# A change to a kernel

A Trainium2 kernel in raw Bass. Each change is traced through the code before it is run; then its result is given, and at the end why.

## The inputs

From the reference program:

~~~python
D_MODEL = 1024
BATCH = 1
SEQ = 256
DEPTH = 2
DEC_BATCH = 8
DEC_SEQ = 1
PAST_LEN = 2048
PAGE_SIZE = 128
N_HEADS = 4
HEAD_DIM = 64
GROUP_W = N_HEADS * HEAD_DIM
A_Q_LORA = 256
A_KV_LORA = 128
A_NOPE = 64
A_ROPE = 32
A_V = HEAD_DIM
ROPE_THETA = 10000.0
B_PATTERNS = ((128, 1), (512, 4), (2048, 16))
B_WIN_MAX = 2048
C_DK = HEAD_DIM
C_DV = HEAD_DIM
D_DK = 128
D_DV = HEAD_DIM
CHUNK = 64
Q_BLOCK = 128
D_FF = 2816
EPS = 1e-6
NEG_BIG = -1e30
MLA_SCALE = 1.0 / math.sqrt(A_NOPE + A_ROPE)
B_SCALE = 1.0 / math.sqrt(HEAD_DIM)
IN_WIDTHS = (A_Q_LORA, A_KV_LORA, A_ROPE,
             GROUP_W, GROUP_W, GROUP_W,
             N_HEADS * C_DK, N_HEADS * C_DK, N_HEADS * C_DV, N_HEADS, N_HEADS, N_HEADS * C_DV,
             N_HEADS * D_DK, N_HEADS * D_DK, N_HEADS * D_DV, N_HEADS * D_DV)
N_IN = sum(IN_WIDTHS)
kernel_name = 'hybrid_mla_dilated_mlstm_hgrn2_step'
~~~

The reference program's inputs, by name, type and shape:

~~~text
x_prompt: float32 [1, 256, 1024]
x_sample: float32 [8, 1, 1024]
cache_mla_latent: float32 [2, 160, 128, 128]
cache_mla_krope: float32 [2, 160, 128, 32]
cache_swa_k: float32 [2, 8, 2048, 4, 64]
cache_swa_v: float32 [2, 8, 2048, 4, 64]
state_mlstm_C: float32 [2, 8, 4, 64, 64]
state_mlstm_n: float32 [2, 8, 4, 64]
state_mlstm_m: float32 [2, 8, 4]
state_hgrn_S: float32 [2, 8, 4, 128, 64]
page_table: int32 [8, 16]
g_ffn1: float32 [2, 1024]
w1_gate: float32 [2, 1024, 2816]
w1_up: float32 [2, 1024, 2816]
w1_down: float32 [2, 2816, 1024]
g_mix: float32 [2, 1024]
w_in: float32 [2, 1024, 3752]
a_gq: float32 [2, 256]
a_wuq: float32 [2, 256, 384]
a_gqn: float32 [2, 64]
a_gqr: float32 [2, 32]
a_gkv: float32 [2, 128]
a_gkr: float32 [2, 32]
a_wukv: float32 [2, 128, 512]
a_gkn: float32 [2, 64]
b_gq: float32 [2, 64]
b_gk: float32 [2, 64]
c_bi: float32 [2, 4]
c_bf: float32 [2, 4]
c_gout: float32 [2, 256]
d_lb_logits: float32 [2, 512]
d_gout: float32 [2, 256]
w_out: float32 [2, 1024, 1024]
g_ffn2: float32 [2, 1024]
w2_gate: float32 [2, 1024, 2816]
w2_up: float32 [2, 1024, 2816]
w2_down: float32 [2, 2816, 1024]
~~~

## The kernel

This version passes the check below. Parts that the changes do not touch are left out, as marked.

~~~python
import concourse.bass as bass
from concourse import mybir
from contextlib import ExitStack
D_MODEL, SEQ, DEPTH, DEC, PAST, PAGE = 1024, 256, 2, 8, 2048, 128
H, HD, GW = 4, 64, 256
QL, KVL, NOPE, ROPE, DK = 256, 128, 64, 32, 128
D_FF, EPS = 2816, 1e-6
PATTERNS = ((128, 1), (512, 4), (2048, 16))
P = 128
NT = SEQ + DEC
KC = D_MODEL // P
FT = D_FF // P
BLK = 3
ROWS = (P, P, DEC)
QKW = NOPE + ROPE
PAGES = PAST // PAGE
NPAT = len(PATTERNS)
# ... lines 18 to 25 left out
SLABS = [(0, W_B, CQ), (BQ, 2 * GW, BQ), (BV, GW, BV), (MQ, 2 * GW, MQ), (MV, GW + 2 * H, MV),
# ... lines 27 to 32 left out
RING = 3
# ... lines 34 to 51 left out
K_SIN = K_COS + BLK * ROPE // 2
K_N = K_SIN + BLK * ROPE // 2
X_MQ, X_MK, X_MV, X_DI, X_CO, X_DG, X_QD, X_F, X_K, X_I, X_LF = 0, 64, 128, 192, 256, 320, 384, 512, 640, 768, 769
X_N = 770
A_SCALE, B_SCALE, M_SCALE, D_SCALE = (NOPE + ROPE) ** -0.5, HD ** -0.5, HD ** -0.5, DK ** -0.5
# ... lines 57 to 63 stand in the diff
N_SCRATCH = 11
CREDIT = 2
OUT_CREDIT = 3
RMAX = bass.bass_isa.ReduceOp.max
def tickets():
    out = []
    for n, (_, _, col) in enumerate(SLABS):
# ... lines 71 to 79 left out
def build(nc, t):
    f32 = mybir.dt.float32
    ACT, ALU, AX = mybir.ActivationFunctionType, mybir.AluOpType, mybir.AxisListType
    MUL, ADD, SUB, MAX, MIN = ALU.mult, ALU.add, ALU.subtract, ALU.max, ALU.min
    ctx = ExitStack()
    with ctx:
# ... lines 86 to 88 left out
        def sem(name):
            if name not in made:
                made[name] = ctx.enter_context(nc.semaphore(name))
            return made[name]
# ... lines 93 to 96 left out
        TM = sb("TM", [P, BLK, TMW])
# ... lines 98 to 116 left out
        sg = sb("sg", [P, 2, NT])
        st = sb("st", [P, 3 * 12])
        rs = sb("rs", [P, 3 * 12])
        rp = sb("rp", [P, 4, BLK * H * ROPE // 2])
# ... lines 121 to 135 left out
        sst = sb("sst", [P, 10])
        decs = sb("decs", [P, 5, (PAGES + 1) * H])
        SB = sb("SB", [P, DEC, NPAT, H])
        jq = sb("jq", [P, 2 * 16 + 3 * 32])
        nst = sb("nst", [P, 16])
        red = sb("red", [P, 2 * HD + 1])
# ... lines 142 to 144 left out
        U = sb("U", [P, 8968])
        def cut(buf, at, *shape):
            n = 1
            for d in shape:
                n *= d
            v = buf[:, at:at + n]
            if len(shape) == 1:
                return v
            names = "abcd"[:len(shape)]
            return v.rearrange("p (" + " ".join(names) + ") -> p " + " ".join(names), **dict(zip(names[1:], shape[1:])))
        actf = act_T[:, :, :].rearrange("p f t -> p (f t)")
# ... lines 156 to 160 left out
        S = cut(U, 4096, H, 3 * P)
# ... lines 162 to 185 left out
        SM = cut(U, 7168, 3, H, DK)
        sqo = cut(U, 3072, 2, 2 * H, HD)
        QD = cut(actf, 0, H, NT)
        FD = cut(actf, H * NT, H, NT)
        KD = cut(actf, 2 * H * NT, H, NT)
        E1 = cut(actf, 3 * H * NT, H, NT)
        D1 = cut(actf, 4 * H * NT, H, NT)
        E1g = cut(actf, 3 * H * NT, BLK, 2 * GW)
        E1v = cut(actf, 3 * H * NT, H, SEQ)
# ... lines 195 to 207 stand in the diff
        Qbc = cut(U, 6144, DEC, GW)
        SI = cut(U, 8192, X_N)
        KB = cut(hf, 0, K_SLOTS, NPAT, GW)
        qm = cut(hf, 0, DEC, GW)
        prod = cut(actf, 3072, NPAT, GW)
        dtmp = bsum[:, 0:2, :, :].rearrange("p a b h -> p a (b h)")
        lsum = mxs[:, 0, :]
        STC = cut(actf, 0, 16, HD)
        STD = cut(actf, 1024, 32, HD)
        OUTER = cut(actf, 3072, 32, HD)
        ps = [ctx.enter_context(nc.psum_tensor(f"bank{i}", [P, 512], f32)) for i in range(8)]
        def bank(i, rows, *shape):
            return cut(ps[i], 0, *shape)[0:rows]
        ident = cst[:, K_ID:K_ID + P]
        Lmask = cut(cst, K_LV, len(LEVELS) - 1, P)
# ... lines 223 to 236 stand in the diff
            eng.wait_ge(loaded[n % RING], (l * (LAYER_SLABS // RING) + more + (n // RING + 1)) * 32)
        def settled(eng):
            eng.sem_inc(sem("settled"), 1)
        block = ctx.enter_context(nc.Block())
        @block.sync
        def _(sp):
            sp.dma_start(pages[:, :], t["page_table"]).then_inc(sem("page_table_loaded"), 16)
            for b in range(2):
                sp.dma_start(xin[:, b, :], t["x_prompt"][0, b * P:(b + 1) * P, :]).then_inc(sem("x_loaded"), 16)
            sp.dma_start(xin[0:DEC, 2, :], t["x_sample"].rearrange("b s d -> (b s) d")).then_inc(sem("x_loaded"), 16)
            for dst, name in ((cst, "constants"), (gcols, "g_col"), (lbx, "lb_col"), (cbias, "c_bias")):
                sp.dma_start(dst[:], t[name]).then_inc(sem("constants_loaded"), 16)
            def ffn(l, f, n0):
                gate, up, down = (t[f"w{f + 1}_{x}"][bass.ds(l, 1)].rearrange("a (c p) n -> p (a c) n", p=P)
                                  for x in ("gate", "up", "down"))
                def gate_up(j, n):
                    dst = ring[:, n % RING, :].rearrange("p (g c n) -> p g c n", g=2, c=KC)
                    sp.dma_start(dst[:, 0], gate[:, :, bass.ds(j * (2 * P), 2 * P)]).then_inc(loaded[n % RING], 16)
                    sp.dma_start(dst[:, 1], up[:, :, bass.ds(j * (2 * P), 2 * P)]).then_inc(loaded[n % RING], 16)
                def down_tile(m, n):
                    dst = ring[:, n % RING, 0:FT * P].rearrange("p (c n) -> p c n", c=FT)
# ... lines 258 to 261 left out
                for j in range(RING):
                    if f == 0:
                        sp.wait_ge(sem("stream_out"), outs + j - 2)
                    else:
                        sp.wait_ge(sem("stream_out"), outs - KC + (OUT_SLABS[j][0] + OUT_SLABS[j][1]))
                    gate_up(j, n0 + j)
                with sp.Fori(1, NG // RING) as i:
                    for r in range(RING):
                        sp.wait_ge(sem("gate_up_out"), tiles + i * (2 * RING) + (2 * r + 2 - 2 * RING))
                        gate_up(i * RING + r, n0 + r)
                for j in range(NG // RING * RING, NG):
                    sp.wait_ge(sem("gate_up_out"), tiles + 2 * (j - RING + 1))
                    gate_up(j, n0 + j)
                for m in range(ND):
                    if m < RING:
                        sp.wait_ge(sem("gate_up_out"), tiles + 2 * (NG + m - RING + 1))
                    else:
                        sp.wait_ge(sem("stream_out"), outs + (m - RING + 1))
                    down_tile(m, n0 + NG + m)
            with sp.Fori(0, DEPTH) as l:
                ffn(l, 0, 0)
                w_in = t["w_in"][bass.ds(l, 1)].rearrange("a (c p) n -> p (a c) n", p=P)
                w_out = t["w_out"][bass.ds(l, 1)].rearrange("a (c p) n -> p (a c) n", p=P)
                def halves(src, c, w, n):
                    dst = ring[:, n % RING, 0:KC * w].rearrange("p (c n) -> p c n", c=KC)
# ... lines 287 to 294 stand in the diff
                sp.wait_ge(sem("page_table_loaded"), 16)
                for i, (c, w, _) in enumerate(SLABS):
                    if i < RING:
                        sp.wait_ge(sem("stream_out"), l * (3 * KC) + (KC - RING + i + 1 + OUT_CREDIT))
                    else:
                        sp.wait_ge(sem("w_in_out"), l * NTK + ends[i - RING])
                    halves(w_in, c, w, FFN_SLABS + i)
# ... lines 302 to 331 stand in the diff
            sp.dma_start(t["y_sample"].rearrange("b s d -> (b s) d"), xin[0:DEC, 2, :]).then_inc(sem("y_stored"), 16)
            sp.wait_ge(sem("y_stored"), 32)
        @block.gpsimd
        def _(pool):
# ... lines 336 to 339 left out
            def shift(l, f):
                n = (PAST - 1) * GW
                for b in range(DEC // 2):
                    pool.wait_ge(sem("ffn_tiles"), l * (2 * FT) + (f * FT + 5 * b + 1 + CREDIT))
                    for x in ("k", "v"):
                        src = t[f"cache_swa_{x}"][bass.ds(l, 1)].rearrange("a b t w -> (a b) (t w)")
                        dst = t[f"s_swa_{x}"][bass.ds(l, 1)].rearrange("a b t w -> (a b) (t w)")
                        i = f * (DEC // 2) + b
# ... lines 348 to 353 stand in the diff
                pool.dma_start(wuq[:, :, :], t["a_wuq"][bass.ds(l, 1)].rearrange("a (c p) n -> p (a c) n", p=P))\
                    .then_inc(sem("small_loaded"), 16)
                pool.dma_start(wukv[:, :, :], t["a_wukv"][bass.ds(l, 1)].rearrange("a p (h n) -> p (a h) n", h=H))\
# ... lines 357 to 359 left out
                for name, c, w in (("mla_latent", CKV, KVL), ("mla_krope", CKR, ROPE), ("swa_k", BK, GW), ("swa_v", BV, GW)):
                    pool.dma_start(t["p_" + name][bass.ds(l, 1)].rearrange("a (b p) w -> p (a b) w", p=P),
                                   TM[:, 0:2, c:c + w]).then_inc(sem("rows_stored"), 16)
                    dst = t["s_" + name][bass.ds(l, 1)]
                    if name[0:3] == "mla":
                        dst = dst.rearrange("a b w -> (a b) w")
                    else:
                        dst = dst[:, :, PAST - 1:PAST, :].rearrange("a b t w -> (a b) (t w)")
                    pool.dma_start(dst, TM[0:DEC, 2, c:c + w]).then_inc(sem("rows_stored"), 16)
                pool.wait_ge(sem("mlstm_state"), l + 1)
                pool.dma_start(t["p_mlstm_C"][bass.ds(l, 1)].rearrange("a h k v -> k (a h) v"), CGS[0:HD, :, 0:HD])\
                    .then_inc(sem("prompt_states_stored"), 16)
                pool.dma_start(t["p_mlstm_n"][bass.ds(l, 1)].rearrange("a h k -> k (a h)").unsqueeze(2),
                               CGS[0:HD, :, HD:HD + 1], allow_slow_non_contiguous=True).then_inc(sem("prompt_states_stored"), 16)
                pool.dma_start(t["p_mlstm_m"][bass.ds(l, 1)].rearrange("a (h o) -> (a h) o", o=1),
                               CG[0:H, 7, SEQ - 1:SEQ]).then_inc(sem("prompt_states_stored"), 16)
                pool.wait_ge(sem("hgrn_state"), l + 1)
                pool.dma_start(t["p_hgrn_S"][bass.ds(l, 1)].rearrange("a h k v -> k (a h) v"), DGS)\
                    .then_inc(sem("prompt_states_stored"), 16)
                scr = t["scratch"][bass.ds(l, 1)].rearrange("a b h x -> (a b) h x")
                for g in range(4):
                    pool.dma_start(scr[:, :, g * HD:(g + 1) * HD],
                                   TM[0:DEC, 2, MQ + g * GW:MQ + (g + 1) * GW].rearrange("b (h d) -> b h d", h=H))\
                        .then_inc(sem("scratch_stored"), 16)
                for x, c in ((X_CO, GATE), (X_DG, GATE + GW)):
                    pool.dma_start(scr[:, :, x:x + HD], TM[0:DEC, 2, c:c + GW].rearrange("b (h d) -> b h d", h=H))\
                        .then_inc(sem("scratch_stored"), 16)
                for g in range(3):
                    pool.dma_start(scr[:, :, X_QD + g * DK:X_QD + (g + 1) * DK], SM[0:DEC, g])\
                        .then_inc(sem("scratch_stored"), 16)
                for g in range(2):
                    pool.dma_start(scr[:, :, X_I + g:X_I + g + 1], gTs[:, g, :].unsqueeze(2), allow_slow_non_contiguous=True)\
                        .then_inc(sem("scratch_stored"), 16)
                def rotary_keys(b):
                    kropes = t["cache_mla_krope"][bass.ds(l, 1)].rearrange("a g p c -> p (a g) c")
# ... lines 395 to 401 stand in the diff
                pool.wait_ge(sem("prompt_states_stored"), (l + 1) * 16 * N_PSTATE)
# ... lines 403 to 424 stand in the diff
                    pool.dma_start(t["s_mlstm_C"][bass.ds(l, 1)].rearrange(
                        "a b h k v -> (a b h) k v")[:, 16 * j:16 * j + 16, :], STC[rows]).then_inc(sem("sample_states_stored"), 16)
                    pool.dma_start(t["s_mlstm_n"][bass.ds(l, 1)].rearrange(
                        "a b h k -> (a b h) k")[:, 16 * j:16 * j + 16], nst[rows]).then_inc(sem("sample_states_stored"), 16)
                    pool.dma_start(t["s_hgrn_S"][bass.ds(l, 1)].rearrange(
# ... lines 430 to 435 stand in the diff
                    .then_inc(sem("window_max_all"), 1)
                pool.wait_ge(sem("mixer_done"), l + 1)
# ... lines 438 to 440 left out
            pool.wait_ge(sem("prompt_states_stored"), DEPTH * N_PSTATE * 16)
            pool.wait_ge(sem("sample_states_stored"), DEPTH * N_SSTATE * 16)
        @block.scalar
        def _(act):
# ... lines 445 to 447 left out
            act.activation(lbs[:, :, 0:H], lbs[:, :, H:2 * H], ACT.Exp).then_inc(sem("lb_exp"), 1)
# ... lines 449 to 465 left out
            def copy_out(l, first, last):
                for k in range(first, last):
                    n, kind, i = TICKETS[k]
                    act.wait_ge(sem("w_in_out"), l * NTK + (k + 1))
                    if kind == "rows":
                        w = GW if n == 4 else SLABS[n][1]
                        dst, src = TM[0:ROWS[i], i, SLABS[n][2]:SLABS[n][2] + w], bank(k % 4, ROWS[i], w)
                    elif kind == "gate":
                        dst, src = sg[0:H, i, :], bank(k % 4, H, NT)
                    else:
                        dst, src = (QD if n == 6 else FD)[:, i, :], bank(k % 4, P, NT)
# ... lines 477 to 483 left out
            with act.Fori(0, DEPTH) as l:
# ... lines 485 to 521 left out
                for j in range(4):
                    rows = slice(32 * j, 32 * j + 32)
# ... lines 524 to 558 left out
                act.activation(D1[:, :, :], QD[:, :, :], ACT.Exp, scale=-1.0).then_inc(sem("dgates_exp"), 1)
                act.wait_ge(sem("forget_ready"), l + 1)
                act.activation(D1[:, :, :], FD[:, :, :], ACT.Ln).then_inc(sem("forget_log"), 1)
                for i, half in enumerate(LEVELS):
                    act.wait_ge(sem("level_diff"), l * len(LEVELS) + (i + 1))
                    if half > 1:
                        dv, ev = (v.rearrange("p h (n r s) -> p (h n) r s", r=2, s=half) for v in (D1v, E1v))
                        act.activation(ev[:, :, 0, :], dv[:, :, 0, :], ACT.Exp, scale=-1.0)
                        act.activation(ev[:, :, 1, :], dv[:, :, 1, :], ACT.Exp).then_inc(sem("level_exp"), 1)
                    else:
                        act.activation(E1v, D1v, ACT.Exp)
                        act.activation(E2[:, :, :], D1v, ACT.Exp, scale=-1.0).then_inc(sem("level_exp"), 1)
# ... lines 571 to 579 left out
                last.then_inc(sem("end_copied"), 1)
                act.wait_ge(sem("squares3"), l + 1)
                inverse_roots(rs, st, [(0, 16, HD)]).then_inc(sem("roots3"), 1)
# ... lines 583 to 588 stand in the diff
                copy_pages(0, 0)
                for b in range(DEC):
                    for c in range(4):
# ... lines 592 to 595 left out
                        if c == 2:
                            act.wait_ge(sem("kr_turned"), l * DEC + (b + 1))
                            act.copy(krT, bank(2, P, 4 * P)).then_inc(sem("kr_copied"), 1)
                        for g in range(4 * c, 4 * c + 4):
                            n = (l * DEC + b) * PAGES + g
                            act.wait_ge(sem("page_out"), n + 1)
                            act.activation(SQ[:, g % 4, :], bank(4 + g % 4, P, GW), ACT.Square).then_inc(sem("page_squared"), 1)
                    act.wait_ge(sem("page_taken"), (l * DEC + b + 1) * PAGES)
# ... lines 604 to 609 stand in the diff
                last.then_inc(sem("oA_copied"), 1)
                for i in range(4):
                    act.wait_ge(sem("q_spread"), l * 4 + (i + 1))
                    last = act.copy(Qbc[:, 2 * i:2 * i + 2, :], bank(i, P, 2, GW))
                last.then_inc(sem("q_spread_copied"), 1)
# ... lines 615 to 622 stand in the diff
                for g in range(2):
                    for h in range(H):
                        src = cut(ps[4 + g], 0, DEC, H)[0:HD, :, h]
                        last = act.copy(o_T[HD * (h % 2):HD * (h % 2) + HD, 4 + 2 * g + h // 2, SEQ:NT], src)
                last.then_inc(sem("states_copied"), 1)
                act.wait_ge(sem("window_shifted_max"), l + 1)
# ... lines 629 to 635 stand in the diff
                for g in range(2):
                    i = 2 * b + g
# ... lines 638 to 640 left out
        def _(dve):
            dve.memset(sqx[:, :], 0.0).then_inc(sem("ffn_tiles"), CREDIT)
            dve.memset(ssum[:, :], 0.0).then_inc(sem("stream_added"), CREDIT)
            dve.memset(sst[:, :], 0.0).then_inc(sem("stream_out"), OUT_CREDIT)
# ... lines 645 to 647 left out
            dve.tensor_tensor(lbs[:, :, H:2 * H], lbx[:, :, :], rep(lbt[:, 0, :], 1, DEPTH), SUB).then_inc(sem("lb_shifted"), 1)
# ... lines 649 to 673 left out
                                             MUL, MUL).then_inc(sem("h_ready"), 1)
# ... lines 675 to 791 left out
                    .then_inc(sem("qk_final"), 1)
# ... lines 793 to 820 left out
                dve.tensor_tensor(CG[r, 7, T], CG[r, 5, T], CG[r, 3, T], ADD).then_inc(sem("mgates_ready"), 1)
# ... lines 822 to 939 left out
                dve.tensor_tensor(ctxT[:, :, SEQ + b], t1, t0, MUL).then_inc(sem("ctx_done"), 1)
            def latent_samples(l):
                for b in range(DEC):
                    for g in range(PAGES):
                        n = (l * DEC + b) * PAGES + g
                        dve.wait_ge(sem("page_squared"), n + 1)
# ... lines 946 to 961 left out
                    dve.tensor_tensor(lmx[:, 2, :], lmx[:, 1, :], new, MAX)
                    dve.drain()
                    dve.tensor_tensor(SA[:, K:], new, lmx[:, 2, :], SUB)
                    sv = SA[:, 0:K].rearrange("p (g h) -> p g h", h=H)
                    dve.tensor_tensor(sv, sv, rep(lmx[:, 2, :], 1, PAGES), SUB).then_inc(sem("latent_shifted"), 1)
# ... lines 967 to 972 stand in the diff
                dve.tensor_tensor(qm[s], rep(TM[s, 2, BQ:BQ + GW], 1, DEC), rep(ident[s, 0:DEC], 2, GW), MUL)
                dve.tensor_tensor(prod[s, 0, :], TM[s, 2, BQ:BQ + GW], TM[s, 2, BK:BK + GW], MUL)
                dve.drain()
                dve.tensor_reduce(nst1[:, 1, :], prod[s, 0, :].rearrange("p (h d) -> p h d", h=H), AX.X, ADD)
                dve.drain()
# ... lines 978 to 1021 stand in the diff
                dve.tensor_copy(HS[:, 1, :], ps[5][r, HD + 1:2 * HD + 1])
                dve.drain()
                dve.scalar_tensor_tensor(sst[r, 4:5], sst[r, 4:5], -1.0, sst[r, 4:5], MUL, MAX)
                dve.drain()
                dve.tensor_tensor(sst[r, 4:5], sst[r, 4:5], sst[r, 9:10], MAX)
                dve.drain()
                dve.reciprocal(sst[r, 4:5], sst[r, 4:5])
# ... lines 1029 to 1040 left out
            def windows(l):
                dve.wait_ge(sem("q_spread_copied"), l + 1)
                settled(dve)
                for b in range(DEC):
                    slot = b % K_SLOTS
                    dve.drain()
                    dve.wait_ge(k_loaded[slot], (l * (DEC // K_SLOTS) + (b // K_SLOTS + 1)) * 16 * NPAT)
# ... lines 1048 to 1109 left out
        def _(pe):
            def turn(out, src, rows):
                return pe.transpose(out, src, ident[0:rows, 0:rows])
# ... lines 1113 to 1123 left out
                pe.wait_ge(sem("h_ready"), l * (3 * KC) + (2 * f + 1) * KC)
# ... lines 1125 to 1193 left out
                pe.wait_ge(sem("qk_final"), l + 1)
# ... lines 1195 to 1248 left out
                pe.wait_ge(sem("mgates_ready"), l + 1)
# ... lines 1250 to 1319 left out
            def values(l, b):
                pe.wait_ge(sem("latent_summed"), l * DEC + (b + 1))
                if b:
                    pe.wait_ge(sem("ctx_done"), l * DEC + b)
                for g in range(PAGES):
                    pe.matmul(ps[3][:, 128:132], lat(b)[:, g, :], PA[:, g * H:(g + 1) * H],
                              start=(g == 0), stop=(g == PAGES - 1))
                pe.matmul(ps[3][:, 132:136], ones[:, 0:P], lsum[:, :], start=True, stop=True).then_inc(sem("ctx_out"), 1)
            def latent_samples(l):
# ... lines 1329 to 1335 stand in the diff
                        pe.wait_ge(sem("lat_copied"), l * (DEC * 4) + (c - 1))
                    for g in range(4):
                        last = turn(bank(c % 2, P, 4, P)[:, g, :], lat(b)[:, 4 * c + g, :], P)
                    last.then_inc(sem("lat_turned"), 1)
                def rotary_scores(b):
                    pe.wait_ge(sem("kr_copied"), l * DEC + (b + 1))
                    if b:
                        pe.wait_ge(sem("ctx_done"), l * DEC + b)
                    for j in range(4):
                        last = pe.matmul(cut(ps[3], 16 * j, 4, H), krT[:, j * P:(j + 1) * P], qrb[:, b], start=True, stop=True)
                    last.then_inc(sem("kr_scores"), 1)
                turn_pages(0, 0)
                for b in range(DEC):
                    for c in range(4):
                        if c < 3:
                            turn_pages(b, c + 1)
# ... lines 1352 to 1360 stand in the diff
                            n = (l * DEC + b) * PAGES + g
                            if b or g >= 4:
                                pe.wait_ge(sem("page_taken"), n - 3)
                            pe.matmul(bank(4 + g % 4, P, GW + DEC * H), latT[:, g, :], wuk[:, :], start=True, stop=True)\
                                .then_inc(sem("page_out"), 1)
# ... lines 1366 to 1370 left out
                pe.wait_ge(sem("ctx_done"), (l + 1) * DEC)
# ... lines 1372 to 1375 left out
            def samples(l):
                s = slice(0, DEC)
# ... lines 1378 to 1381 left out
                pe.matmul(bank(6, P, DEC, H), ones[s, 0:P], nsm[:, 1], start=True, stop=True)
                for g in range(2):
# ... lines 1384 to 1390 stand in the diff
                settled(pe)
                for g in range(2):
                    last = turn(bank(4 + g, HD, 32), HS[:, g, :], 32)
# ... lines 1394 to 1396 left out
                pe.wait_ge(sem("window_v_loaded"), (l + 1) * DEC * NPAT * 16)
# ... lines 1398 to 1404 left out
            def w_out(l):
                pe.wait_ge(sem("states_copied"), l + 1)
                pe.wait_ge(sem("mixer_done"), l + 1)
                for i, (m0, k) in enumerate(OUT_SLABS):
# ... lines 1409 to 1411 left out
                    for m in range(m0, m0 + k):
                        pe.wait_ge(sem("stream_added"), l * (3 * KC) + (KC + m + 1))
# ... lines 1414 to 1421 left out
                pe.wait_ge(sem("h_ready"), l * (3 * KC) + 2 * KC)
# ... lines 1423 to 1481 left out
def kernel(**x):
# ... lines 1483 to 1511 left out
    t["scratch"] = nc.dram_tensor("scratch", (DEPTH, DEC, H, X_N), f32, kind="Internal").ap()
# ... lines 1513 to 1525 left out
~~~

## The check

Each version is built for the chip and then run in the instruction-level simulator with its race detector on. The run must end, and the outputs must be finite and agree with the reference within bounds. A version can fail by a data race, a semaphore race, a deadlock, NaN or inf, wrong values, a read of memory that it has not written, or a refusal by the build. The simulator fills memory that was never written with NaN and refuses most reads of bytes that still belong to an earlier tile. The race detector takes semaphore waits and drains, with what follows from them, as order. Queue order serves between TensorE's matmuls and transposes, except in the row-tile case below; on another engine it does not order a compute instruction's write after an earlier compute instruction's read, whatever the distance. It also counts as data races, when nothing orders them, two engines on one PSUM bank and 32-partition quadrant, reads included; two matmuls from different row tiles of one tiling mode into one bank and quadrant; and two Pool instructions in which different Q7 cores both read or both write the same 16 partitions, the cores being counted from each operand's start partition. A wait on an engine's compute instruction covers its earlier compute instructions. Most reads of SBUF or PSUM bytes last written under another tensor's name are refused, padding included.

## Change 1, to the kernel above

~~~diff
--- before.py
+++ after.py
@@ -57,7 +57,8 @@
 X_MIN = -43.0
 RING_LAT = 2 * RING
 K_SLOTS = 2
-KR_SP = 4
+KR_EARLY = 3
+KR_SP = 6
 N_STORE = 8
 N_PSTATE = 4
 N_SSTATE = 3 * 4 + 1
@@ -195,13 +196,13 @@
         D1v = cut(actf, 4 * H * NT, H, SEQ)
         CG = cut(hf, 0, KC, NT)
         latU = cut(U, 0, DEC - RING_LAT, PAGES, KVL)
-        kr = cut(U, 4096, DEC, PAGES * ROPE)
-        krT = cut(actf, 5120, 4 * P)
+        krU = cut(U, 4096, DEC - KR_EARLY, PAGES * ROPE)
+        krT = cut(U, 7680, 4 * P)
         def lat(b):
             if b >= RING_LAT:
                 return latU[:, b - RING_LAT]
             return cut(ring[:, (FFN_SLABS + len(SLABS) + b // 2) % RING, :], (b % 2) * PAGES * KVL, PAGES, KVL)
-        SQ = cut(actf, 4096, 4, GW)
+        SQ = cut(U, 6656, 4, GW)
         latT = cut(hf, 0, PAGES, P)
         num, rsk, SA, PA, ssq = (decs[:, i, :] for i in range(5))
         VB = cut(U, 0, DEC, NPAT, GW)
@@ -223,14 +224,19 @@
         selh = cut(cst, K_SELH, H, P)
         cos = cut(cst, K_COS, BLK, ROPE // 2)
         sin = cut(cst, K_SIN, BLK, ROPE // 2)
+        def kr(b):
+            if b >= KR_EARLY:
+                return krU[:, b - KR_EARLY]
+            return (cut(actf, FT * NT - PAGES * ROPE, PAGES * ROPE), rp[:, :, :].rearrange("p a n -> p (a n)")[:, 0:PAGES * ROPE],
+                    sg[:, :, :].rearrange("p a n -> p (a n)")[:, 0:PAGES * ROPE])[b]
         def rotary(b):
-            return kr[:, b, :].rearrange("p (g c) -> p g c", g=PAGES)
+            return kr(b).rearrange("p (g c) -> p g c", g=PAGES)
         def rep(ap, at, n):
             shape = list(ap.shape)
             return ap.unsqueeze(at).broadcast_to(shape[:at] + [n] + shape[at:])
         loaded = [sem(f"slot_loaded_{i}") for i in range(RING)]
-        lat_loaded = [sem(f"latent_loaded_{b}") for b in range(DEC)]
-        kr_loaded = [sem(f"rotary_keys_loaded_{b}") for b in range(DEC)]
+        pages_loaded = [sem(f"pages_loaded_{b}") for b in range(DEC)]
+        kr_loaded = [sem(f"rotary_keys_loaded_{b}") for b in range(KR_SP, DEC)]
         k_loaded = [sem(f"window_k_loaded_{i}") for i in range(K_SLOTS)]
         ends = [max(i for i, k in enumerate(TICKETS) if k[0] == n) + 1 for n in range(len(SLABS))]
         def slab_arrived(eng, l, n, more=0):
@@ -287,8 +293,8 @@
                     for k in range(0, KC, KC // 2):
                         sp.dma_start(dst[:, k:k + KC // 2], src[:, k:k + KC // 2, c:c + w]).then_inc(loaded[n % RING], 16)
                 def sample_pages(b, cache, dst, done):
+                    settled(sp)
                     src = t[cache][bass.ds(l, 1)].rearrange("a g p c -> p (a g) c")
-                    settled(sp)
                     with sp.Fori(0, PAGES) as i:
                         page = sp.value_load(pages[0:1, bass.ds(i + b * PAGES, 1)], min_val=0, max_val=src.shape[1] - 1)
                         sp.dma_start(dst[:, bass.ds(i, 1), :], src[:, bass.ds(page, 1), :]).then_inc(done, 16)
@@ -302,30 +308,46 @@
                 for b in range(RING_LAT):
                     if b % 2 == 0:
                         sp.wait_ge(sem("w_in_out"), l * NTK + ends[len(SLABS) - RING + b // 2])
-                    sample_pages(b, "cache_mla_latent", lat(b), lat_loaded[b])
+                    sample_pages(b, "cache_mla_latent", lat(b), pages_loaded[b])
+                sp.wait_ge(sem("h_ready"), l * (3 * KC) + 2 * KC)
+                sp.wait_ge(sem("qk_final"), l + 1)
+                sp.wait_ge(sem("mgates_ready"), l + 1)
+                for b in range(KR_EARLY):
+                    sample_pages(b, "cache_mla_krope", rotary(b), pages_loaded[b])
                 sp.wait_ge(sem("mixed_turned"), (l + 1) * 4)
                 sp.wait_ge(sem("scratch_stored"), (l + 1) * 16 * N_SCRATCH)
                 sp.wait_ge(sem("prompt_states_stored"), (l + 1) * 16 * N_PSTATE)
-                for b in range(KR_SP):
-                    sample_pages(b, "cache_mla_krope", rotary(b), kr_loaded[b])
+                scr = t["scratch"][bass.ds(l, 1)].rearrange("a b h x -> (a b) h x")
+                for b in range(KR_EARLY, KR_SP):
+                    sample_pages(b, "cache_mla_krope", rotary(b), pages_loaded[b])
+                    if b > KR_EARLY:
+                        continue
+                    for j in range(4):
+                        rows = slice(32 * j, 32 * j + 32)
+                        for dst, src in ((SI[rows, :], scr.rearrange("b h x -> (b h) x")),
+                                         (STC[rows], t["state_mlstm_C"][bass.ds(l, 1)].rearrange(
+                                             "a b h k v -> (a b h) k v")[:, 16 * j:16 * j + 16, :]),
+                                         (nst[rows], t["state_mlstm_n"][bass.ds(l, 1)].rearrange(
+                                             "a b h k -> (a b h) k")[:, 16 * j:16 * j + 16]),
+                                         (sst[rows, 0:1], t["state_mlstm_m"][bass.ds(l, 1)].rearrange(
+                                             "a b (h o) -> (a b h) o", o=1)),
+                                         (STD[rows], t["state_hgrn_S"][bass.ds(l, 1)].rearrange(
+                                             "a b h k v -> (a b h) k v")[:, 32 * j:32 * j + 32, :])):
+                            sp.dma_start(dst, src).then_inc(sem("state_loaded"), 16)
                 for b in range(RING_LAT, DEC):
-                    sample_pages(b, "cache_mla_latent", lat(b), lat_loaded[b])
+                    sample_pages(b, "cache_mla_latent", lat(b), pages_loaded[b])
                 for i, (m, k) in enumerate(OUT_SLABS):
                     sp.wait_ge(sem("ctx_out"), l * DEC + (2 * i + 2))
                     halves(w_out, m * P, k * P, FFN_SLABS + len(SLABS) + i)
-                def window(x, b, dst, done):
-                    src = t[f"cache_swa_{x}"][bass.ds(l, 1)].rearrange("a b t w -> (a b) t w")
-                    for i, (w, d) in enumerate(PATTERNS):
-                        sp.dma_start(dst[:, i, :], src[b, PAST - w:PAST - w + (w // d - 1) * d + 1:d, :]).then_inc(done, 16)
-                sp.wait_ge(sem("ctx_done"), (l + 1) * DEC)
-                for b in range(DEC):
-                    window("v", b, VB[:, b], sem("window_v_loaded"))
+                cache = t["cache_swa_k"][bass.ds(l, 1)].rearrange("a b t w -> (a b) t w")
                 for b in range(DEC):
                     if b == 0:
                         sp.wait_ge(sem("q_spread"), (l + 1) * 4)
                     if b >= K_SLOTS:
                         sp.wait_ge(sem("window_products"), l * DEC + (b - K_SLOTS + 1))
-                    window("k", b, KB[:, b % K_SLOTS], k_loaded[b % K_SLOTS])
+                    for i, (w, d) in enumerate(PATTERNS):
+                        sp.dma_start(KB[:, b % K_SLOTS, i, :], cache[b, PAST - w:PAST - w + (w // d - 1) * d + 1:d, :])\
+                            .then_inc(k_loaded[b % K_SLOTS], 16)
                 ffn(l, 1, FFN_SLABS + MIX_SLABS)
             sp.wait_ge(sem("y_turned"), 6)
             sp.dma_start(t["y_prompt"][0].rearrange("(b p) d -> p b d", p=P), xin[:, 0:2, :]).then_inc(sem("y_stored"), 16)
@@ -348,6 +370,34 @@
                         pool.dma_start(dst[i:i + 1, 0:n].rearrange("a (q n) -> (a q) n", q=64),
                                        src[i:i + 1, GW:GW + n].rearrange("a (q n) -> (a q) n", q=64))\
                             .then_inc(sem("window_shifted"), 16)
+            qd, fd, kd = (jq[:, 32 + 32 * g:64 + 32 * g] for g in range(3))
+            q, k = jq[:, 0:16], jq[:, 16:32]
+            def state_d(l):
+                pool.drain()
+                pool.wait_ge(sem("state_m"), l + 1)
+                pool.tensor_tensor(OUTER, rep(kd, 2, HD), rep(SI[:, X_DI:X_DI + HD], 1, 32), MUL)
+                pool.tensor_tensor(STD, STD, rep(fd, 2, HD), MUL)
+                pool.drain()
+                pool.tensor_tensor(STD, STD, OUTER, ADD)
+                pool.drain()
+                pool.tensor_tensor(OUTER, STD, rep(qd, 2, HD), MUL).then_inc(sem("state_d_products"), 1)
+            def state_c(l):
+                pool.drain()
+                pool.wait_ge(sem("state_exp"), l + 1)
+                settled(pool)
+                pool.tensor_scalar(k, k, sst[:, 8:9], M_SCALE, MUL, MUL)
+                pool.tensor_scalar(cut(actf, 0, 1024), cut(actf, 0, 1024), sst[:, 7:8], None, MUL)
+                pool.tensor_scalar(nst[:, :], nst[:, :], sst[:, 7:8], None, MUL)
+                pool.drain()
+                pool.wait_ge(sem("state_d_summed"), l + 1)
+                O16 = OUTER[:, 0:16, :]
+                pool.tensor_tensor(O16, rep(k, 2, HD), rep(SI[:, X_MV:X_MV + HD], 1, 16), MUL)
+                pool.tensor_tensor(nst[:, :], nst[:, :], k, ADD)
+                pool.drain()
+                pool.tensor_tensor(STC, STC, O16, ADD)
+                pool.tensor_tensor(k, nst[:, :], q, MUL)
+                pool.drain()
+                pool.tensor_tensor(O16, STC, rep(q, 2, HD), MUL).then_inc(sem("states_updated"), 1)
             with pool.Fori(0, DEPTH) as l:
                 pool.dma_start(gains[:, :], t["gains"][bass.ds(l, 1)].rearrange("a n -> (a n)").partition_broadcast(P))\
                     .then_inc(sem("small_loaded"), 16)
@@ -395,7 +445,8 @@
                     settled(pool)
                     with pool.Fori(0, PAGES) as i:
                         page = pool.value_load(pages[0:1, bass.ds(i + b * PAGES, 1)], min_val=0, max_val=kropes.shape[1] - 1)
-                        pool.dma_start(rotary(b)[:, bass.ds(i, 1), :], kropes[:, bass.ds(page, 1), :]).then_inc(kr_loaded[b], 16)
+                        pool.dma_start(rotary(b)[:, bass.ds(i, 1), :], kropes[:, bass.ds(page, 1), :])\
+                            .then_inc(kr_loaded[b - KR_SP], 16)
                 pool.wait_ge(sem("page_table_loaded"), 16)
                 pool.wait_ge(sem("mixed_turned"), (l + 1) * 4)
                 pool.wait_ge(sem("scratch_stored"), (l + 1) * 16 * N_SCRATCH)
@@ -403,22 +454,20 @@
                 for b in range(DEC):
                     if b + KR_SP < DEC:
                         rotary_keys(b + KR_SP)
+                    pool.drain()
                     pool.wait_ge(sem("latent_max"), l * DEC + b + 1)
                     settled(pool)
                     pool.partition_all_reduce(lmx[:, 1, :], lmx[:, 0, :], P, RMAX).then_inc(sem("latent_max_all"), 1)
+                    if b == 2:
+                        state_d(l)
+                    if b == 4:
+                        state_c(l)
                 pool.wait_ge(sem("ctx_done"), (l + 1) * DEC)
-                pool.wait_ge(sem("scratch_stored"), (l + 1) * 16 * N_SCRATCH)
-                for j in range(4):
-                    rows = slice(32 * j, 32 * j + 32)
-                    pool.dma_start(SI[rows, :], scr.rearrange("b h x -> (b h) x")).then_inc(sem("state_loaded"), 16)
-                    pool.dma_start(STC[rows], t["state_mlstm_C"][bass.ds(l, 1)].rearrange(
-                        "a b h k v -> (a b h) k v")[:, 16 * j:16 * j + 16, :]).then_inc(sem("state_loaded"), 16)
-                    pool.dma_start(nst[rows], t["state_mlstm_n"][bass.ds(l, 1)].rearrange(
-                        "a b h k -> (a b h) k")[:, 16 * j:16 * j + 16]).then_inc(sem("state_loaded"), 16)
-                    pool.dma_start(sst[rows, 0:1], t["state_mlstm_m"][bass.ds(l, 1)].rearrange(
-                        "a b (h o) -> (a b h) o", o=1)).then_inc(sem("state_loaded"), 16)
-                    pool.dma_start(STD[rows], t["state_hgrn_S"][bass.ds(l, 1)].rearrange(
-                        "a b h k v -> (a b h) k v")[:, 32 * j:32 * j + 32, :]).then_inc(sem("state_loaded"), 16)
+                cache = t["cache_swa_v"][bass.ds(l, 1)].rearrange("a b t w -> (a b) t w")
+                for b in range(DEC):
+                    for i, (w, d) in enumerate(PATTERNS):
+                        pool.dma_start(VB[:, b, i, :], cache[b, PAST - w:PAST - w + (w // d - 1) * d + 1:d, :])\
+                            .then_inc(sem("window_v_loaded"), 16)
                 pool.wait_ge(sem("states_updated"), l + 1)
                 for j in range(4):
                     rows = slice(32 * j, 32 * j + 32)
@@ -430,6 +479,7 @@
                         "a b h k v -> (a b h) k v")[:, 32 * j:32 * j + 32, :], STD[rows]).then_inc(sem("sample_states_stored"), 16)
                 pool.dma_start(t["s_mlstm_m"][bass.ds(l, 1)].rearrange("a b (h o) -> (a b h) o", o=1),
                                sst[0:32, 3:4]).then_inc(sem("sample_states_stored"), 16)
+                pool.drain()
                 pool.wait_ge(sem("window_max"), l + 1)
                 settled(pool)
                 pool.partition_all_reduce(wmx[:, 2, :], wmx[:, 0, :], P, RMAX)\
@@ -583,6 +633,8 @@
                 for i in range(4):
                     act.wait_ge(sem("mixed_out"), l * 4 + (i + 1))
                     act.copy(o_T[:, 4 + i, 0:SEQ], bank(4 + i, P, SEQ)).then_inc(sem("mixed_turned"), 1)
+                act.wait_ge(sem("scratch_stored"), (l + 1) * 16 * N_SCRATCH)
+                act.wait_ge(sem("prompt_states_stored"), (l + 1) * 16 * N_PSTATE)
                 def copy_pages(b, c):
                     act.wait_ge(sem("lat_turned"), (l * DEC + b) * 4 + (c + 1))
                     act.copy(latT[:, 4 * c:4 * c + 4, :], bank(c % 2, P, 4, P)).then_inc(sem("lat_copied"), 1)
@@ -604,6 +656,9 @@
                     inverse_roots(rsk, ssq, [(0, PAGES * H, NOPE)]).then_inc(sem("page_roots"), 1)
                     act.wait_ge(sem("latent_shifted"), l * DEC + (b + 1))
                     act.activation(PA, SA, ACT.Exp, scale=A_SCALE).then_inc(sem("latent_exp"), 1)
+                    if b == 3:
+                        act.wait_ge(sem("state_m"), l + 1)
+                        act.activation(sst[:, 7:10], sst[:, 4:7], ACT.Exp).then_inc(sem("state_exp"), 1)
                 act.wait_ge(sem("oA_out"), l + 1)
                 for i in range(2):
                     last = act.copy(o_T[:, i, :], bank(4 + i, P, NT))
@@ -615,8 +670,6 @@
                 act.wait_ge(sem("vnew_turned"), l + 1)
                 act.copy(wmx[:, 1, :], bank(6, P, DEC * H))
                 act.copy(vT[:, :, :], bank(7, P, 2, DEC)).then_inc(sem("vnew_copied"), 1)
-                act.wait_ge(sem("state_m"), l + 1)
-                act.activation(sst[:, 7:10], sst[:, 4:7], ACT.Exp).then_inc(sem("state_exp"), 1)
                 act.wait_ge(sem("squares4"), l + 1)
                 inverse_roots(rs[0:32], st[0:32], [(0, 2, HD)]).then_inc(sem("roots4"), 1)
                 act.wait_ge(sem("states_turned"), l + 1)
@@ -629,7 +682,6 @@
                 act.activation(SB[:, :, :, :], SB[:, :, :, :], ACT.Exp, scale=B_SCALE)
                 act.activation(wmx[:, 3, :], wmx[:, 3, :], ACT.Exp, scale=B_SCALE).then_inc(sem("window_exp"), 1)
                 act.wait_ge(sem("rows_stored"), (l + 1) * 16 * N_STORE)
-                act.wait_ge(sem("scratch_stored"), (l + 1) * 16 * N_SCRATCH)
                 norm(l, 2)
                 ffn(l, 1)
             for b in range(BLK):
@@ -967,6 +1019,29 @@
                     dve.wait_ge(sem("latent_exp"), l * DEC + (b + 1))
                     dve.tensor_reduce(lsum[:, :], PA[:, 0:K].rearrange("p (g h) -> p h g", h=H), AX.X, ADD)\
                         .then_inc(sem("latent_summed"), 1)
+                    if b == 2:
+                        dve.wait_ge(sem("state_loaded"), (l + 1) * 16 * 20)
+                        for j in range(4):
+                            r = slice(32 * j, 32 * j + 32)
+                            dve.tensor_copy(jq[r, 0:32].rearrange("p (g k) -> p g k", g=2),
+                                             SI[r, 0:2 * HD].rearrange("p (g k) -> p g k", g=2)[:, :, 16 * j:16 * j + 16])
+                            dve.tensor_copy(jq[r, 32:128].rearrange("p (g k) -> p g k", g=3),
+                                             SI[r, X_QD:X_I].rearrange("p (g k) -> p g k", g=3)[:, :, 32 * j:32 * j + 32])
+                        dve.tensor_tensor(sst[:, 2:3], sst[:, 0:1], SI[:, X_LF:X_LF + 1], ADD)
+                        dve.drain()
+                        dve.tensor_tensor(sst[:, 3:4], sst[:, 2:3], SI[:, X_I:X_I + 1], MAX)
+                        dve.drain()
+                        dve.tensor_tensor(sst[:, 4:5], sst[:, 2:3], sst[:, 3:4], SUB)
+                        dve.tensor_tensor(sst[:, 5:6], SI[:, X_I:X_I + 1], sst[:, 3:4], SUB)
+                        dve.tensor_scalar(sst[:, 6:7], sst[:, 3:4], -1.0, None, MUL).then_inc(sem("state_m"), 1)
+                    if b == 4:
+                        dve.wait_ge(sem("state_d_products"), l + 1)
+                        dve.tensor_reduce(red[:, HD + 1:], OUTER.rearrange("p k v -> p v k"), AX.X, ADD)\
+                            .then_inc(sem("state_d_summed"), 1)
+                    if b == 6:
+                        dve.wait_ge(sem("states_updated"), l + 1)
+                        dve.tensor_reduce(red[:, 0:HD], OUTER[:, 0:16, :].rearrange("p k v -> p v k"), AX.X, ADD)
+                        dve.tensor_reduce(red[:, HD:HD + 1], jq[:, 16:32], AX.X, ADD).then_inc(sem("states_summed"), 1)
                 context(l, DEC - 1)
             def spread(l):
                 s = slice(0, DEC)
@@ -978,44 +1053,6 @@
                 dve.tensor_tensor(nsm[:, 1], rep(nst1[:, 1, :], 1, DEC), rep(ident[s, 0:DEC], 2, H), MUL)\
                     .then_inc(sem("q_masked"), 1)
             def states(l):
-                dve.wait_ge(sem("state_loaded"), (l + 1) * 16 * 20)
-                for j in range(4):
-                    r = slice(32 * j, 32 * j + 32)
-                    dve.tensor_copy(jq[r, 0:32].rearrange("p (g k) -> p g k", g=2),
-                                    SI[r, 0:2 * HD].rearrange("p (g k) -> p g k", g=2)[:, :, 16 * j:16 * j + 16])
-                    dve.tensor_copy(jq[r, 32:128].rearrange("p (g k) -> p g k", g=3),
-                                    SI[r, X_QD:X_I].rearrange("p (g k) -> p g k", g=3)[:, :, 32 * j:32 * j + 32])
-                dve.tensor_tensor(sst[:, 2:3], sst[:, 0:1], SI[:, X_LF:X_LF + 1], ADD)
-                dve.drain()
-                dve.tensor_tensor(sst[:, 3:4], sst[:, 2:3], SI[:, X_I:X_I + 1], MAX)
-                dve.drain()
-                dve.tensor_tensor(sst[:, 4:5], sst[:, 2:3], sst[:, 3:4], SUB)
-                dve.tensor_tensor(sst[:, 5:6], SI[:, X_I:X_I + 1], sst[:, 3:4], SUB)
-                dve.tensor_scalar(sst[:, 6:7], sst[:, 3:4], -1.0, None, MUL).then_inc(sem("state_m"), 1)
-                qd, fd, kd = (jq[:, 32 + 32 * g:64 + 32 * g] for g in range(3))
-                dve.tensor_tensor(OUTER, rep(kd, 2, HD), rep(SI[:, X_DI:X_DI + HD], 1, 32), MUL)
-                dve.tensor_tensor(STD, STD, rep(fd, 2, HD), MUL)
-                dve.drain()
-                dve.tensor_tensor(STD, STD, OUTER, ADD)
-                dve.drain()
-                dve.tensor_tensor(OUTER, STD, rep(qd, 2, HD), MUL)
-                dve.drain()
-                dve.tensor_reduce(red[:, HD + 1:], OUTER.rearrange("p k v -> p v k"), AX.X, ADD)
-                dve.wait_ge(sem("state_exp"), l + 1)
-                q, k = jq[:, 0:16], jq[:, 16:32]
-                dve.tensor_scalar(k, k, sst[:, 8:9], M_SCALE, MUL, MUL)
-                dve.drain()
-                O16 = OUTER[:, 0:16, :]
-                dve.tensor_tensor(O16, rep(k, 2, HD), rep(SI[:, X_MV:X_MV + HD], 1, 16), MUL)
-                dve.drain()
-                dve.scalar_tensor_tensor(cut(actf, 0, 1024), cut(actf, 0, 1024), sst[:, 7:8], cut(actf, 3072, 1024), MUL, ADD)
-                dve.scalar_tensor_tensor(nst[:, :], nst[:, :], sst[:, 7:8], k, MUL, ADD)
-                dve.drain()
-                dve.tensor_tensor(O16, STC, rep(q, 2, HD), MUL)
-                dve.tensor_tensor(k, nst[:, :], q, MUL)
-                dve.drain()
-                dve.tensor_reduce(red[:, 0:HD], O16.rearrange("p k v -> p v k"), AX.X, ADD)
-                dve.tensor_reduce(red[:, HD:HD + 1], k, AX.X, ADD).then_inc(sem("states_updated"), 1)
                 dve.wait_ge(sem("red_out"), l + 1)
                 r = slice(0, 32)
                 dve.tensor_copy(sst[r, 4:5], ps[5][r, HD:HD + 1])
@@ -1329,7 +1366,7 @@
                 pe.wait_ge(sem("mixed_turned"), (l + 1) * 4)
                 def turn_pages(b, c):
                     if c == 0:
-                        pe.wait_ge(lat_loaded[b], (l + 1) * (PAGES * 16))
+                        pe.wait_ge(pages_loaded[b], (l + 1) * ((2 if b < KR_SP else 1) * PAGES * 16))
                     if b:
                         pe.wait_ge(sem("lat_copied"), (l * DEC + b) * 4 + (c - 1))
                     elif c >= 2:
@@ -1352,9 +1389,10 @@
                         elif b + 1 < DEC:
                             turn_pages(b + 1, 0)
                         if c == 2:
-                            pe.wait_ge(kr_loaded[b], (l + 1) * (PAGES * 16))
+                            if b >= KR_SP:
+                                pe.wait_ge(kr_loaded[b - KR_SP], (l + 1) * (PAGES * 16))
                             for j in range(4):
-                                last = turn(bank(2, P, 4, P)[:, j, :], kr[:, b, j * P:(j + 1) * P], P)
+                                last = turn(bank(2, P, 4, P)[:, j, :], kr(b)[:, j * P:(j + 1) * P], P)
                             last.then_inc(sem("kr_turned"), 1)
                         pe.wait_ge(sem("lat_copied"), (l * DEC + b) * 4 + (c + 1))
                         for g in range(4 * c, 4 * c + 4):
@@ -1384,7 +1422,7 @@
                     last = turn(bank(7, P, 2, DEC)[:, g, :], TM[s, 2, BV + g * P:BV + (g + 1) * P], DEC)
                 last.then_inc(sem("vnew_turned"), 1)
                 pe.wait_ge(sem("oA_copied"), l + 1)
-                pe.wait_ge(sem("states_updated"), l + 1)
+                pe.wait_ge(sem("states_summed"), l + 1)
                 pe.matmul(bank(5, 32, 2 * HD + 1), cst[:, K_SELJ:K_SELJ + 32], red[:, :], start=True, stop=True)\
                     .then_inc(sem("red_out"), 1)
                 pe.wait_ge(sem("heads_ready"), l + 1)
~~~

### Trace

1. Hunks in order.
- Constants: `KR_EARLY = 3`, `KR_SP = 6`.
- Views: `kr` becomes `krU` (U 4096, 5 slots of 512) plus three early slots; `krT` goes to U 7680, `SQ` to U 6656.
- `kr(b)`: b=0 tail of `actf`, b=1 `rp`, b=2 `sg`. `lat_loaded` becomes `pages_loaded`; `kr_loaded` shrinks to b=6,7.
- `sample_pages`: `settled(sp)` moves up a line.
- SP: early key loads, state loads moved in from Pool, window-v loads moved out, `ctx_done` wait gone.
- Pool: `state_d`, `state_c`, drains, window-v loads.
- ACT: two waits before the page copies, `state_exp` inside the sample loop, one late wait removed.
- DVE: state preparation at b=2, reductions at b=4 and b=6; `states` loses its head.
- PE: new counts on `pages_loaded`, `kr(b)`, wait on `states_summed`.

2. Space in U. `latU` is 2·16·128 = 4096 columns, 0..4096. `krU` is 5·512, 4096..6656. `SQ` is 4·256, 6656..7680. `krT` is 512, 7680..8192. `SI` is 770, 8192..8962 of 8968. None overlap.

3. `SM` is U 7168..8704, under SQ, krT and SI, and Pool stores it to scratch. Can ACT overwrite it too early? ACT now waits `scratch_stored` and `prompt_states_stored` after `mixed_turned`. These are the conditions under which the old `kr` filled 6656..8192. SP takes the same three waits before loading `SI`. Those waits close the store.

4. `actf` has 22·264 = 5808 columns. STC 0..1024, STD 1024..3072, OUTER 3072..5120, kr(0) 5296..5808. D1 ends at 5·1056 = 5280, so kr(0) may load while D1 is live. The FFN's use of the tail ends before `h_ready` reaches l·24+16: the mixer norm follows the FFN's down products. STC and STD load only after `mixed_turned`; old SQ and krT, which lay under OUTER, have moved.

5. Early slots: `rp` has 4·192 = 768 columns, `sg` 528, each needing 512. SP waits `qk_final` and `mgates_ready`, both DVE increments late in the rotation and gate work. Does anything read `sg` or `rp` afterwards? The bodies after those increments, and the source of `gTs`, are left out. No printed line reads either one after them. In layer 1, ACT refills `sg` long after PE's read of kr(2).

6. Page semaphores. For b=0..5, one layer adds 16·16 latent and 16·16 key, total 512; PE waits (l+1)·512. Only completion of every DMA reaches it, so a mixture of partial increments cannot satisfy it. For b=6,7 the wait is 256, and `kr_loaded[b-6]` receives 256 from Pool. kr(b) is read at c=2, after `turn_pages(b,0)` passed the 512 wait. In the next layer SP increments again only after `w_in_out` of that layer.

7. Does the combined wait make a cycle? Latents 0..5 need `w_in_out`; keys 0..2 need norm, rotation and gates; keys 3..5 need `mixed_turned` and the stores. None needs page processing. ACT's new waits need Pool stores that Pool issues before its sample loop. No back edge appears.

8. State loads: j=0..3 times five destinations is 20 DMAs, issued once at b=3 (`continue` skips b=4,5), matching `(l + 1) * 16 * 20`. SP waited for scratch stores, so SI's DRAM source has landed. The old Pool `scratch_stored` wait remains at the head of its loop.

9. Handshake by trip. b=2: Pool reduces and increments `latent_max_all`, then `state_d` waits `state_m`; DVE reaches it after `latent_exp` for b=2, which needs only that reduction. b=3: ACT waits `state_m`, then gives `state_exp`. b=4: Pool increments `latent_max_all`, then `state_c` waits `state_exp` (given) and `state_d_summed`. DVE gives that after `latent_exp` b=4 and `state_d_products`, produced at b=2. b=6: DVE waits `states_updated`; Pool needs nothing more of DVE for it. b=7 needs no state signal. No deadlock.

10. Pool hazards. `state_d` opens with a drain after the all-reduce. OUTER and the product STD write different bytes; drain; STD += OUTER; drain; OUTER is rewritten. `state_c`: three scalings, drain, O16 and nst+k both read k; drain; STC+O16 and k=nst·q; drain; O16. The rewrite of k follows a drain after its readers. All operands start at partition 0 and span 128, so core k stays on its own partitions. The Trainium skill's GPSIMD page warns that consecutive Pool instructions are no barrier between cores; the all-reduces are therefore the risk, and each has `pool.drain()` before it, with `state_d`/`state_c` draining after it.

11. OUTER across engines: DVE's reduction at b=4 ends before O16 is written, by `state_d_summed`. DVE's read at b=6 follows `states_updated`. `prod` (actf 3072..3840) is rewritten by DVE in `spread`; is that ordered after the read? The b=7 trip contains `dve.drain()` after `lmx[:, 2, :]`, which closes it.

12. `sst`: ACT reads columns 4..6, and DVE later overwrites column 4. ACT's `state_exp` is waited by Pool, whose `states_updated` DVE waits; the chain also covers DVE's read of column 9. Pool reads jq, SI, STD and nst after `state_m`, which covers DVE's wait on `state_loaded`.

13. Arithmetic: the decayed STC plus k⊗v is the old fused multiply-add split in two; nst likewise; `k = nst*q` feeds `red[:, HD]`. The D part is unchanged. PE waits `states_summed`, attached to the last reduction, which covers the earlier ones on DVE. Bank 5 still waits `oA_copied`.

14. Removed waits. Window-v loads on Pool keep `ctx_done`, so VB 0..6144 follows the last reads of latU and krU; 24 DMAs meet PE's count. Key windows wait `q_spread`, and PE reaches that after `ctx_done`. ACT's `scratch_stored` wait was moved earlier in the same stream. Qbc (6144..8192) follows `q_spread` for krU and krT, and `page_taken` for SQ.

15. Reuse in layer 1: the waits protecting STC, nst and sst from stores still in flight are in left-out lines; the next layer's loads come after a whole FFN. Printed lines show no failure there.

16. Operands: Pool instructions touch SBUF only, fp32, with scalars at [P,1]; `rep` views are broadcast reads. Semaphores drop by six and gain three. Moving `settled(sp)` has no data effect.

17. No fault follows from the printed lines. The riskiest new access is the early load into `rp` and `sg`; `sp.wait_ge(sem("mgates_ready"), l + 1)`, with `qk_final`, is the line that orders it. Remaining risk lies in unseen readers of those buffers. The forecast is a pass.

Verdict before the run: it passes the check (chance of passing: 77 in 100).

### Result

The version passed the check.

## Why change 1 passed

A near version failed with a data race:

~~~text
RaceCondition: Single-core race (core 0)
WRITE(U) without proper synchronization with prior op READ(U) that updates scratch_stored to 112, but this WRITE only waited on scratch_stored >= 0. The prior op is SDMA packets on SWDGE queue 0 (qPoolDynamic) engines 0,1,2,3,4,5,6,7 (#29 on engine 0).
Prior Instruction I-2192 :  PL DMACopy out=[dt.float32@scratch_set:R[Pool_tmp_2190][[770, 32], [1, 1], [1, 128]], R64[Pool_bcreg1_lo:Pool_bcreg1_hi]] in=[dt.float32@U_set+7168:[[8968, 8], [128, 4], [1, 128]], R64[Pool_bcreg1_lo:Pool_bcreg1_hi]] queue=qPoolDynamic mode=Copy oob_is_err=True cce_op=AluOpType.bypass single_packet=False ant_dge_precooked=False  update:S[scratch_stored]+=16
[cut]
~~~

From that version to this one (the hunks that bear on the fault; 12 others are left out):

~~~diff
--- before.py
+++ after.py
@@ -633,4 +634,6 @@
                     act.wait_ge(sem("mixed_out"), l * 4 + (i + 1))
                     act.copy(o_T[:, 4 + i, 0:SEQ], bank(4 + i, P, SEQ)).then_inc(sem("mixed_turned"), 1)
+                act.wait_ge(sem("scratch_stored"), (l + 1) * 16 * N_SCRATCH)
+                act.wait_ge(sem("prompt_states_stored"), (l + 1) * 16 * N_PSTATE)
                 def copy_pages(b, c):
                     act.wait_ge(sem("lat_turned"), (l * DEC + b) * 4 + (c + 1))
@@ -680,5 +683,4 @@
                 act.activation(wmx[:, 3, :], wmx[:, 3, :], ACT.Exp, scale=B_SCALE).then_inc(sem("window_exp"), 1)
                 act.wait_ge(sem("rows_stored"), (l + 1) * 16 * N_STORE)
-                act.wait_ge(sem("scratch_stored"), (l + 1) * 16 * N_SCRATCH)
                 norm(l, 2)
                 ffn(l, 1)
~~~

The closest danger was the new home of `SQ`. It now covers U 6656..7680, while `SM` covers U 7168..8704 and is still being stored by Pool's DMAs into scratch. Keys for b=0..2 load before SP's `scratch_stored` wait, so ACT can begin squaring pages while those stores are in flight. The passing version closes this with `act.wait_ge(sem("scratch_stored"), (l + 1) * 16 * N_SCRATCH)`, placed after `mixed_turned` and before `copy_pages`.

The near version had that wait only after `window_exp`. Its message names a READ at `U_set+7168`, [128, 4] by [1, 128], the first of the three `SM` stores: 4+2+1 = 7 DMAs, hence 112. That store reads U 7168..7680. The writer's instruction is cut off; likely it is ACT's `Square` into `SQ` slot 2 or 3, since `krT` starts at 7680 and `krU` ends at 6656. "only waited on scratch_stored >= 0" fits the missing wait.

The deciding rule comes from the message and the check: a write must be ordered after a DMA's read. The skill's DMA page adds that only the full semaphore count means completion. The original kernel had `SQ` in `actf`, away from `SM`, and loaded no keys before that wait.

The trace in hindsight. Step 3 decided it: it placed `SM` under `SQ` and `krT`, and closed the overlap with ACT's early `scratch_stored` wait, which the near run shows is needed.

Step 4 is false where it says "old SQ and krT, which lay under OUTER": `OUTER` is actf 3072..5120 and old `krT` was 5120..5632, so only old `SQ` (4096..5120) lay under it. Old `krT` overlapped the new kr(0), 5296..5808.

Step 5 (readers of `rp` and `sg`) and step 15 (layer 1 reuse) rested on left-out lines. The pass settles both for the simulator; a chip run was not run.

To carry over. When a scratch buffer moves onto bytes that a DMA is still storing, and part of the work is started earlier, check that the engine writing it waits for that store's full count itself or through its inputs.
